# Hybrid attention and recurrence layer with product-key expert routing

A Trainium2 kernel in Tile, and a series of changes to it. Each change is traced through the code, then its result is given.

The kernel projects queries, keys, values and recurrence inputs with matmuls on operands split into a high and a low F32R part, and normalises the mixed result into hT. Much of the other work is written as Python generators held in sides; each tick() lets them issue some more instructions between weight groups, and Tile orders all instructions by the tiles that they touch. Routing takes the sixteen best of fifty candidate key pairs for each head, spreads the gates into Gs, sends them to the DRAM tile Gd and builds index lists A and B. Expert activations go to the DRAM tiles Ad, through dense tiles or through fetched rows. The loop over order fetches value rows, gates and activations for each list entry, accumulates the value rows weighted by gate times activation in the eight PSUM banks yb, and finish normalises and stores each half.

## The inputs

The reference program's inputs, by name, type and shape:

~~~text
x: float32 [1, 256, 2048]
positions: int32 [1, 256]
w_in: float32 [1, 2048, 5120]
conv_w: float32 [1, 4, 1024]
conv_b: float32 [1, 1024]
rg_w_a: float32 [1, 8, 128, 128]
rg_b_a: float32 [1, 1024]
rg_w_x: float32 [1, 8, 128, 128]
rg_b_x: float32 [1, 1024]
lru_lambda: float32 [1, 1024]
gn_attn: float32 [1, 1024]
gn_rec: float32 [1, 1024]
w_out: float32 [1, 2048, 2048]
ln1_g: float32 [1, 2048]
ln1_b: float32 [1, 2048]
peer_wq: float32 [1, 2048, 2048]
peer_keys1: float32 [1, 128, 128]
peer_keys2: float32 [1, 128, 128]
peer_u: float32 [1, 16384, 2048]
peer_v: float32 [1, 16384, 2048]
ln2_g: float32 [1, 2048]
ln2_b: float32 [1, 2048]
~~~

## The kernel

This version passes the check below. Parts that the changes do not touch are left out, as marked.

~~~python
import math
from contextlib import ExitStack
import numpy as np
import concourse.bass as bass
import concourse.tile as tile
from concourse import mybir
from concourse._compat import with_exitstack
F32 = mybir.dt.float32
F32R = mybir.dt.float32r
F16 = mybir.dt.float16
I32 = mybir.dt.int32
U32 = mybir.dt.uint32
AF = mybir.ActivationFunctionType
ALU = mybir.AluOpType
AX = mybir.AxisListType
PSUM = bass.MemoryType.PSUM
P = 128
D = 2048
ND = D // P
T = 256
NT = T // P
H = 8
HD = 128
KTOP = 16
NK = 128
ALPHA = 2.0 ** 0.25
EPS = 1e-5
EPS_SCALED = EPS / math.sqrt(2.0)
MASK = -1e30
LOWEST = -3.0e38
CAND = [(a, b) for a in range(KTOP) for b in range(KTOP) if (a + 1) * (b + 1) <= KTOP]
NCAND = len(CAND)
CSEG = []
for _a in range(5):
    CSEG.append((sum((KTOP // (i + 1)) for i in range(_a)), _a, 1, KTOP // (_a + 1)))
CSEG.append((CSEG[-1][0] + CSEG[-1][3], 5, 3, 2))
CSEG.append((CSEG[-1][0] + 6, 8, 8, 1))
V_CONVW, V_CONVB, V_BA, V_BX, V_LAM, V_GNA, V_GNR, V_G1, V_B1 = 0, 32, 40, 48, 56, 64, 72, 80, 96
NVEC = 112
TWO_PI = 2.0 * math.pi
TURN_SCALE = float(np.nextafter(np.float32(TWO_PI), np.float32(0)))
PIECE_LOG = (20, 9, -2)
RND = 1.5 * 2.0 ** 23
GATE_SCALE = 2.0 ** 15
D0 = 48
LISTS = {"A": (0, D0, 28, 9, 38), "B": (D0, NK, 45, 16, 62)}
WQ_EVERY, WQ_TICK = 1000, 2
U_EVERY, U_TICK, C_TICK, MIX_SPAN, M_EVERY, F_EVERY = 1000, 4, 2.4, 1.0, -6, 2
L_TICK, M_TICK, PAIR_FETCH = 0.5, 2.0, (2, 2, 0, 4)
START = [(0, 0, 256), (1, 0, 512), (0, 256, 512), (1, 512, 1024), (0, 512, 1024)]
QUIET = 3
SLOT_WAIT, PACE_1 = 2.0, 1.0
TAIL_POOL = (4, 6, 8, 10)
V_KEYS = (0.8, 0.83)
STAGED = 80
CHOICE = [(0, None), (1, None), (2, 0), (3, 0), (2, 1), (3, 1)]
PRE, HOTS, ROWS = 0, 4, 5
RAWS, HIS, LOS = 4, 4, 3
SEND_RATE, SEND_RATE_1 = 1.2, 0.12
def _turn_parts(scale):
    f = (scale / TWO_PI) % 1.0
    if f > 0.5:
        f -= 1.0
    hi = round(f * 2.0 ** 12) / 2.0 ** 12
    mid = round((f - hi) * 2.0 ** 24) / 2.0 ** 24
    lo = f - hi - mid
    return hi, mid, lo
@with_exitstack
def hybrid_layer_kernel(ctx: ExitStack, tc: tile.TileContext, t):
    nc = tc.nc
    dve, act, pool, pe = nc.vector, nc.scalar, nc.gpsimd, nc.tensor
    const = ctx.enter_context(tc.tile_pool(name="const", bufs=1))
    big = ctx.enter_context(tc.tile_pool(name="big", bufs=1))
    stream = ctx.enter_context(tc.tile_pool(name="stream", bufs=3))
    psum = ctx.enter_context(tc.tile_pool(name="psum", bufs=8, space=PSUM))
    dram = ctx.enter_context(tc.tile_pool(name="dram", bufs=1, space=bass.MemoryType.DRAM))
    in_order = tc.keep_in_program_order
    def bank(name):
        return psum.tile([P, 512], F32, tag="ps", name=name)
    sides = []
    def side(gen, rate=None):
        sides.append([gen, 0.0, rate])
    def tick(n=1.0):
        for s in list(sides):
            s[1] += n if s[2] is None else s[2]
            while s[1] > 0:
                c = next(s[0], None)
                if c is None:
                    sides.remove(s)
                    break
                s[1] -= c
    def flush():
        while sides:
            tick()
    def load(src):
        raw = stream.tile([P, 1024], F32, tag="raw", name="raw", bufs=RAWS)
        nc.sync.dma_start(raw, src)
        return raw
    def weights(src, eng=None):
        return split(load(src), eng)
    def split(raw, eng=None):
        hi = stream.tile([P, 1024], F32R, tag="hi", name="hi", bufs=HIS)
        lo = stream.tile([P, 1024], F32R, tag="lo", name="lo", bufs=LOS)
        act.copy(hi, raw)
        (eng or dve).tensor_sub(lo, raw, hi.bitcast(F32))
        return hi, lo
    def mm3(out, ah, al, bh, bl, start, stop):
        pe.matmul(out, ah, bh, start=start, stop=False)
        pe.matmul(out, al, bh, start=False, stop=False)
        pe.matmul(out, ah, bl, start=False, stop=stop)
    xhl = big.tile([P, ND, 2, T], F32R, tag="act", name="xhl")
    def load_x(u, raw, d0=0, d1=4):
        r3 = raw.rearrange("p (d t) -> p d t", d=4)[:, d0:d1]
        hi = xhl[:, 4 * u + d0:4 * u + d1, 0, :]
        act.copy(hi, r3)
        dve.tensor_sub(xhl[:, 4 * u + d0:4 * u + d1, 1, :], r3, hi.bitcast(F32))
    def start(w):
        raws = [stream.tile([P, 1024], F32, tag="raw", name="raw", bufs=RAWS) for _ in range(2)]
        hi = stream.tile([P, 1024], F32R, tag="hi", name="hi", bufs=HIS)
        lo = stream.tile([P, 1024], F32R, tag="lo", name="lo", bufs=LOS)
        for x, c0, c1 in START:
            nc.sync.dma_start(raws[x][:, c0:c1], (t["xT"][0], w)[x][:, c0:c1])
        for x, c0, c1 in START:
            if x == 0:
                load_x(0, raws[0], c0 // T, c1 // T)
            else:
                act.copy(hi[:, c0:c1], raws[1][:, c0:c1])
                dve.tensor_sub(lo[:, c0:c1], raws[1][:, c0:c1], hi[:, c0:c1].bitcast(F32))
        return hi, lo
    front = ExitStack()
    misc = front.enter_context(tc.tile_pool(name="misc", bufs=1))
    small = front.enter_context(tc.tile_pool(name="small", bufs=2))
    fr = front.enter_context(tc.tile_pool(name="front", bufs=1))
    def f8(shape, name, dt=F32):
        return fr.tile(shape, dt, tag="f8", name=name, bufs=11)
    ident = const.tile([P, P], F32, name="ident")
    identr = const.tile([P, P], F32R, name="identr")
    vec = const.tile([P, NVEC], F32, name="vec")
    keysT = const.tile([P, 2, NK], F32, name="keysT")
    iota = const.tile([P, NK], F32, name="iota")
    pidx = const.tile([P, 1], F32, name="pidx")
    mult_c = misc.tile([P, 384], F32, name="mult_c")
    bias_c = misc.tile([P, 384], F32, name="bias_c")
    pos_i = misc.tile([P, NT], I32, name="pos_i")
    freq = misc.tile([P, 64], F32, name="freq")
    rope = misc.tile([P, 2, NT, 2, 2, 64], F32, name="rope")
    def setup():
# ... lines 148 to 160 left out
        pos_f = misc.tile([P, NT], F32, name="pos_f")
        dve.tensor_copy(pos_f, pos_i)
        RW = [P, NT, 64]
        ang, acc, piece, tr, rd, fine = (misc.tile(RW, F32, name=n) for n in
# ... lines 165 to 167 left out
        def wrap(x):
            dve.tensor_scalar(rd, x, RND, RND, op0=ALU.add, op1=ALU.subtract)
            dve.tensor_sub(x, x, rd)
# ... lines 171 to 197 left out
    def rsqrt(dst, src, scale, eps, post, pl, tag):
        w = list(src.shape)
        y = pl.tile(w, F32, tag=tag + "y", name="rs_y", bufs=1)
        q = pl.tile(w, F32, tag=tag + "q", name="rs_q", bufs=1)
        dve.tensor_scalar(y, src, scale, eps, op0=ALU.mult, op1=ALU.add)
        act.activation(q, y, AF.Sqrt, bias=0.0, scale=1.0)
        dve.reciprocal(dst, q)
        dve.tensor_tensor(q, dst, dst, op=ALU.mult)
        dve.tensor_tensor(q, q, y, op=ALU.mult)
        dve.tensor_scalar(q, q, -0.5 * post, 1.5 * post, op0=ALU.mult, op1=ALU.add)
        dve.tensor_tensor(dst, dst, q, op=ALU.mult)
# ... lines 209 to 211 left out
    def project(c, name):
        ps = [bank(f"{name}{i}") for i in range(NT)]
        for g in range(8):
            if c == 0 and g % 2 == 0 and g:
                load_x(g // 2, load(t["xT"][g // 2]))
            wh, wl = weights(t["w_qkv"][c, g]) if c or g else start(t["w_qkv"][c, g])
            for j in range(2):
                dt = 2 * g + j
                for i in range(NT):
                    mm3(ps[i], xhl[:, dt, 0, i * P:(i + 1) * P], xhl[:, dt, 1, i * P:(i + 1) * P],
                        wh[:, j * 512:(j + 1) * 512], wl[:, j * 512:(j + 1) * 512],
                        start=dt == 0, stop=dt == ND - 1)
            if c or g >= QUIET:
                tick()
        return ps
    def rotate(ps, which, half):
        dst = f8([P, 4, T], f"{'qk'[which]}T{half}")
        qkT[which, half] = dst
        rot = []
        for i in range(NT):
            src = ps[i].rearrange("p (h d) -> p h d", h=4)
            A = small.tile([P, 4, HD], F32, tag="ropeA", name="ropeA")
            B = small.tile([P, 4, HD], F32, tag="ropeB", name="ropeB", bufs=1)
            tab = rope[:, which, i]
            cos = tab[:, 0].rearrange("p a b -> p (a b)").unsqueeze(1).to_broadcast([P, 4, HD])
            dve.tensor_tensor(A, src, cos, op=ALU.mult)
            for s in range(2):
                dve.tensor_tensor(B[:, :, 64 * s:64 * s + 64], src[:, :, 64 - 64 * s:128 - 64 * s],
                                  tab[:, 1, s:s + 1, :].to_broadcast([P, 4, 64]), op=ALU.mult)
            dve.tensor_add(A, A, B)
            rot.append(A)
            yield 1
        for i in range(NT):
            tp = bank("rtp")
            for h in range(4):
                pe.transpose(tp[:, h * P:(h + 1) * P], rot[i][:, h, :], ident)
            act.copy(dst[:, :, i * P:(i + 1) * P], tp.rearrange("p (h d) -> p h d", h=4))
            yield 1
    PART = ((0, 128), (128, 384))
    def attend(half, ps):
# ... lines 252 to 257 left out
        for pair in range(2):
# ... lines 259 to 266 left out
            for h in hs:
                sc = scs[h]
                s = small.tile([P, 384], F32, tag="s", name="s")
                mx = small.tile([P, NT], F32, tag="mx", name="mx")
                p = small.tile([P, 384], F32, tag="p", name="p")
                den = small.tile([P, NT], F32, tag="den", name="den")
# ... lines 273 to 275 left out
                nmx = small.tile([P, NT], F32, tag="nmx", name="nmx")
# ... lines 277 to 289 left out
            for h in hs:
# ... lines 291 to 293 left out
                pT[h] = small.tile([P, 384], F32, tag="pT", name="pT")
# ... lines 295 to 308 left out
    def attn_mix():
        ssq = misc.tile([P, NT], F32, name="ssq")
        ra = misc.tile([P, NT], F32, name="ra")
# ... lines 312 to 322 left out
        for i in range(NT):
            for q in range(2):
# ... lines 325 to 327 left out
                raw = small.tile([P, 4, P], F32, tag="ropeA", name="mraw")
# ... lines 329 to 334 left out
    sp2 = const.tile([P, 8], F32, name="sp2")
    sp4 = const.tile([P, 8], F32, name="sp4")
    hb = const.tile([P, 16], F32, name="hb")
    ones = const.tile([P, P], F32, name="ones")
    def decay():
        lam = vec[:, V_LAM:V_LAM + 8]
        e1, e2, e3 = (misc.tile([P, 8], F32, name=n) for n in ("e1", "e2", "e3"))
# ... lines 342 to 364 left out
        dve.tensor_scalar(sp4, e1, -4.0, None, op0=ALU.mult)
    def pair(ps, wh, wl, sl, m, dt):
        if dt:
            pe.matmul(ps[:, 0:T], wl[:, sl], m[:, dt, 0, :], start=False, stop=False)
        pe.matmul(ps, wh[:, sl], m[:, dt].rearrange("p a t -> p (a t)"), start=dt == 0, stop=dt == ND - 1)
        if not dt:
            pe.matmul(ps[:, 0:T], wl[:, sl], m[:, dt, 0, :], start=False, stop=False)
    def triple(ps, wh, wl, sl, m, dt):
        pe.matmul(ps[:, 0:T], wh[:, sl], m[:, dt, 0, :], start=dt == 0, stop=False)
        pe.matmul(ps[:, 0:T], wh[:, sl], m[:, dt, 1, :], start=False, stop=False)
        pe.matmul(ps[:, 0:T], wl[:, sl], m[:, dt, 0, :], start=False, stop=dt == ND - 1)
    def fold(dst, ps, pl):
        tmp = pl.tile([P, T], F32, tag="fold", name="fold")
        act.copy(tmp, ps[:, T:2 * T])
        dve.tensor_tensor(dst, ps[:, 0:T], tmp, op=ALU.add)
    wg = f8([P, 2, 8, P], "wg")
    rg = {}
    def inputs_of(n, ps):
        xr = small.tile([P, T], F32, tag="xr", name="xr")
# ... lines 384 to 403 left out
        nt = small.tile([P, T], F32, tag="xr", name="nt")
# ... lines 405 to 418 left out
    def gate_of(n, ps):
        ge, rec, sqp = rg["ge"], rg["rec"], rg["sqp"]
        fold(ge[:, n, :], ps, small)
        act.activation(ge[:, n, :], ge[:, n, :], AF.Gelu_apprx_tanh, bias=0.0, scale=1.0)
        yield 1
        dve.tensor_tensor(rec[:, n, :], rec[:, n, :], ge[:, n, :], op=ALU.mult)
        act.activation(sqp[:, n, :], rec[:, n, :], AF.Square, bias=0.0, scale=1.0)
        yield 1
        if n == 7:
            yield from rec_mix()
    mixR = []
    def rec_mix():
# ... lines 431 to 434 left out
        rr = misc.tile([P, T], F32, name="rr")
# ... lines 436 to 445 left out
    def recur(ns):
        for n in ns:
            ps = bank("rec")
            for q in range(2):
                wh, wl = weights(t["w_rec"][n, q])
                for j in range(8):
                    pair(ps, wh, wl, slice(j * P, (j + 1) * P), xhl, 8 * q + j)
                tick()
            side(inputs_of(n, ps) if n < 8 else gate_of(n - 8, ps))
# ... lines 455 to 463 left out
            def both(ps=ps):
                yield from attend(1, ps)
                yield from attn_mix()
# ... lines 467 to 479 left out
    st = misc.tile([P, NT, 4, 6], F32, name="st")
# ... lines 481 to 500 left out
    def evac_out(nch):
        for i in range(NT):
            zc = z[i][:, nch * 512:(nch + 1) * 512]
            if nch < 3:
                dve.tensor_tensor(zc, zp[nch][i], zc, op=ALU.add)
                dve.bn_stats(st[:, i, nch, :], zc)
            else:
                dve.bn_stats(st[:, i, nch, :], zp[nch][i])
                act.copy(zc, zp[nch][i])
# ... lines 510 to 517 left out
    hT = big.tile([P, ND, 2, T], F32R, tag="act", name="hT")
    cf = []
    for i in range(NT):
        mv = small.tile([P, 2], F32, tag=f"mv{i}", name="mv")
        dve.bn_aggr(mv, st[:, i].rearrange("p a b -> p (a b)"))
        rs = small.tile([P, 1], F32, tag=f"rs{i}", name="rs")
        rsqrt(rs, mv[:, 1:2], 1.0, EPS_SCALED, 1.0, small, f"ln{i}")
        cf.append((mv[:, 0:1], rs))
    for q in range(4):
        for i in range(NT):
# ... lines 528 to 532 left out
            raw = small.tile([P, 4, P], F32, tag="ropeA", name="hraw")
            for j in range(4):
                dt = 4 * q + j
                act.activation(raw[:, j, :], tp[:, j * P:(j + 1) * P], AF.Identity,
                               bias=vec[:, V_B1 + dt:V_B1 + dt + 1], scale=vec[:, V_G1 + dt:V_G1 + dt + 1])
            hi = hT[:, 4 * q:4 * q + 4, 0, i * P:(i + 1) * P]
            dve.tensor_copy(hi, raw)
            dve.tensor_sub(hT[:, 4 * q:4 * q + 4, 1, i * P:(i + 1) * P], raw, hi.bitcast(F32))
    front.close()
    rt = ctx.enter_context(tc.tile_pool(name="route", bufs=1))
    gather = ctx.enter_context(tc.tile_pool(name="gather", bufs=ROWS))
    low = ExitStack()
    gpool = low.enter_context(tc.tile_pool(name="gpool", bufs=1))
    Gs = gpool.tile([P, NK, P], F32, name="Gs")
    Gd = dram.tile([NK, P, T], F32, name="Gd")
    sco = [gather.tile([P, 8, T], F32, tag="row", name=f"sco{x}") for x in range(2)]
    ex = gather.tile([P, 8, T], F32, tag="row", name="ex")
    eqs = gather.tile([P, 8, T], F32, tag="row", name="eqs")
    eqs = eqs.rearrange("p a b -> p (a b)")[:, 0:2 * KTOP * NCAND].rearrange("p (x k c) -> p x k c", x=2, k=KTOP)
    ex = ex.rearrange("p a b -> p (a b)")[:, 0:6 * P].rearrange("p (i c h k) -> p i c h k", i=NT, c=3, h=H)
    slot = rt.tile([P, 2, T], F16, name="slot")
    gate = rt.tile([P, 2, T], F16, name="gate")
    irep = rt.tile([P, NK, 4], F16, name="irep")
    iotab = rt.tile([P, NK], F16, name="iotab")
    upper = rt.tile([P, NK], F32, name="upper")
    pick = rt.tile([P, 4, P], F16, name="pick")
    quarter = rt.tile([P, 1], F32, name="quarter")
    def tables():
        pool.iota(irep, pattern=[[1, NK], [0, 4]], base=0, channel_multiplier=0,
                  allow_small_or_imprecise_dtypes=True)
        pool.tensor_copy(iotab, iota)
        pool.affine_select(upper, ones, pattern=[[1, NK]], compare_op=ALU.is_gt, fill=0.0, base=0,
                           channel_multiplier=-1)
        dve.tensor_scalar(quarter, pidx, 1.0 / 32.0, -15.5 / 32.0, op0=ALU.mult, op1=ALU.add)
        dve.tensor_scalar(quarter, quarter, RND, RND, op0=ALU.add, op1=ALU.subtract)
        m32 = rt.tile([P, 4, 32], F32, tag="qf", name="m32", bufs=2)
        pool.iota(m32, pattern=[[0, 4], [1, 32]], base=0, channel_multiplier=0,
# ... lines 570 to 574 left out
    def top16(vals, idx, s):
        dve.max(vals[:, 0:8], s)
        dve.max_index(idx[:, 0:8], vals[:, 0:8], s)
        dve.match_replace(s, vals[:, 0:8], s, LOWEST)
        dve.max(vals[:, 8:16], s)
        dve.max_index(idx[:, 8:16], vals[:, 8:16], s)
    def scores(gq, ps):
        r0 = 4 * (gq % 2)
        for j in range(4):
            qf = rt.tile([P, T], F32, tag="qf", name="qf", bufs=2)
            act.copy(qf, ps[j][:, 0:T])
            if j % 2 == 0:
                sc = bank("ks")
            for i in range(NT):
                c0 = (2 * (j % 2) + i) * NK
                pe.matmul(sc[:, c0:c0 + NK], qf[:, i * P:(i + 1) * P], keysT[:, j % 2, :], start=True, stop=True)
            if j % 2:
                act.copy(sco[gq // 2][:, r0 + j - 1:r0 + j + 1, :], sc.rearrange("p (j k) -> p j k", j=2))
                yield 0.1
        ready.add(gq)
    def choose(gq, half=None):
        r0 = 4 * (gq % 2)
        tiles = range(NT) if half is None else [half]
        G4 = len(tiles) * 2
        u = PACE_1 if half == 1 else 1.0
        vals = rt.tile([P, G4, 2, KTOP], F32, tag="vals", name="vals")
        idx = rt.tile([P, G4, 2, KTOP], U32, tag="idx", name="idx")
        for n, i in enumerate(tiles):
            for j in range(4):
                g4, f = 2 * n + j // 2, j % 2
                top16(vals[:, g4, f], idx[:, g4, f], sco[gq // 2][:, r0 + j, i * P:(i + 1) * P])
                yield 0.65 * u
        idf = rt.tile([P, G4, 2, KTOP], F32, tag="idf", name="idf")
        dve.tensor_copy(idf, idx)
        dve.tensor_scalar(idf[:, :, 0, :], idf[:, :, 0, :], float(NK), None, op0=ALU.mult)
        cs = rt.tile([P, G4, NCAND], F32, tag="cs", name="cs")
        ce = rt.tile([P, G4, NCAND], F32, tag="ce", name="ce")
        for dst, src in ((cs, vals), (ce, idf)):
            for off, a0, na, nb in CSEG:
                dve.tensor_tensor(dst[:, :, off:off + na * nb].rearrange("p h (a b) -> p h a b", a=na),
                                  src[:, :, 0, a0:a0 + na].unsqueeze(3).to_broadcast([P, G4, na, nb]),
                                  src[:, :, 1, 0:nb].unsqueeze(2).to_broadcast([P, G4, na, nb]), op=ALU.add)
            yield 0.8 * u
        top = rt.tile([P, G4, KTOP], F32, tag="top", name="top")
        pos = rt.tile([P, G4, KTOP], U32, tag="idx", name="pos")
        for g4 in range(G4):
            top16(top[:, g4], pos[:, g4], cs[:, g4])
            yield 0.55 * u
        pf = rt.tile([P, G4, KTOP], F32, tag="vals", name="pf")
        dve.tensor_copy(pf, pos)
        gt = rt.tile([P, G4, KTOP], F32, tag="gt", name="gt")
        dve.tensor_tensor(gt, top, top[:, :, 0:1].to_broadcast([P, G4, KTOP]), op=ALU.subtract)
        act.activation(gt, gt, AF.Exp, bias=0.0, scale=1.0)
        eid = rt.tile([P, G4, KTOP], F32, tag="idf", name="eid")
        for g4 in range(G4):
            shp = [P, KTOP, NCAND]
            eq = eqs[:, g4 % 2]
            dve.tensor_tensor(eq, iota[:, 0:NCAND].unsqueeze(1).to_broadcast(shp),
                              pf[:, g4].unsqueeze(2).to_broadcast(shp), op=ALU.is_equal)
            yield 0.9 * u
            dve.tensor_tensor(eq, eq, ce[:, g4, :].unsqueeze(1).to_broadcast(shp), op=ALU.mult)
            yield 0.9 * u
            dve.tensor_reduce(eid[:, g4], eq, axis=AX.X, op=ALU.add)
            yield 0.9 * u
        den = rt.tile([P, G4], F32, tag="gden", name="gden")
        dve.tensor_reduce(den, gt, axis=AX.X, op=ALU.add)
        dve.tensor_scalar(den, den, ALPHA / GATE_SCALE, None, op0=ALU.mult)
        dve.reciprocal(den, den)
        for n, i in enumerate(tiles):
            hs = slice(2 * gq, 2 * gq + 2)
            g2 = slice(2 * n, 2 * n + 2)
            dve.tensor_tensor(ex[:, i, 2, hs], gt[:, g2], den[:, g2].unsqueeze(2).to_broadcast([P, 2, KTOP]),
                              op=ALU.mult)
            dve.tensor_scalar(ex[:, i, 0, hs], eid[:, g2], 1.0 / NK, -63.5 / NK, op0=ALU.mult, op1=ALU.add)
            dve.tensor_scalar(ex[:, i, 0, hs], ex[:, i, 0, hs], RND, RND, op0=ALU.add, op1=ALU.subtract)
            dve.scalar_tensor_tensor(ex[:, i, 1, hs], ex[:, i, 0, hs], -float(NK), eid[:, g2],
                                     op0=ALU.mult, op1=ALU.add)
        yield 0.7 * len(tiles) * u
    def slots(i):
        yield SLOT_WAIT * (1.0 if i == 0 else PACE_1)
        tp = bank("stp")
        for c in range(3):
            pe.transpose(tp[:, c * P:(c + 1) * P], ex[:, i, c].rearrange("p h k -> p (h k)"), ident)
        sl = slice(i * P, (i + 1) * P)
        act.copy(slot[:, :, sl], tp[:, 0:256].rearrange("p (a t) -> p a t", a=2))
        act.copy(gate[:, 0, sl], tp[:, 256:384])
        dve.tensor_sub(gate[:, 1, sl], tp[:, 256:384], gate[:, 0, sl])
        yield 0.8
    G_SHAPE = [P, NK, 4]
    done = set()
    def across(x):
        return x.unsqueeze(1).to_broadcast(G_SHAPE)
    def spread(half, staged):
        wait = []
        stage = []
        def finish():
# ... lines 671 to 677 left out
            if t0 < staged:
                if t0 % 16 == 0:
                    stage.append(gather.tile([P, NK, 16], F32, tag="row", name="stage"))
# ... lines 681 to 685 left out
        for t0 in range(0, P, 4):
            sl = slice(half * P + t0, half * P + t0 + 4)
            oa = rt.tile(G_SHAPE, F16, tag="ta", name="oa", bufs=HOTS)
            ob = rt.tile(G_SHAPE, F16, tag="tb", name="ob", bufs=HOTS)
# ... lines 690 to 693 left out
            dve.tensor_tensor(ob, irep, across(slot[:, 1, sl]), op=ALU.is_equal)
            if len(wait) > HOTS - 2:
                finish()
            yield 0.7
            parts = []
            for x in range(2):
                pt = rt.tile(G_SHAPE, F16, tag=f"tp{x}", name=f"part{x}", bufs=HOTS)
                dve.tensor_tensor(pt, oa, across(gate[:, x, sl]), op=ALU.mult)
                parts.append(pt)
            wait.append((t0, oa, ob, parts))
# ... lines 704 to 707 left out
        for n, x in enumerate(stage):
            act.copy(Gs[:, :, 16 * n:16 * n + 16], x)
    def send(half):
        for c in range(0, NK, 8):
            in_order(act.dma_start(
                Gd[c:c + 8, :, half * P:(half + 1) * P].rearrange("i p t -> p i t"), Gs[:, c:c + 8, :]))
            yield 1.0
        done.add(("sent", half))
    lists = {}
    for which, (lo, hi, t0_end, t1_start, tiles) in LISTS.items():
        lists[which] = dict(lo=lo, hi=hi, t0_end=t0_end, t1_start=t1_start, tiles=tiles,
                            idx=const.tile([P, tiles], I32, name=f"lidx{which}"),
                            valid=const.tile([P, tiles], F32, name=f"valid{which}"))
    idx4 = const.tile([P, 4, lists["B"]["tiles"]], I32, name="idx4")
    bad = const.tile([P, 8], F32, name="bad")
    flag = const.tile([P, 1], I32, name="flag")
    def listing(which):
        L = lists[which]
        lo, hi, TL = L["lo"], L["hi"], L["tiles"]
        C = hi - lo
        cls = rt.tile([P, 3, C], F32, tag="cls", name="cls")
        run = rt.tile([P, 3, C], F32, tag="run", name="run")
        pp = rt.tile([P, 2, C], F32, tag="pp", name="pp")
# ... lines 731 to 737 left out
        tot = rt.tile([P, 4], F32, tag="tot", name="tot")
# ... lines 739 to 744 left out
        base = rt.tile([P, 8], F32, tag="base", name="base")
# ... lines 746 to 762 left out
        atb = rt.tile([P, C], F16, tag="atb", name="atb")
        pkb = rt.tile([P, C], F16, tag="pkb", name="pkb")
# ... lines 765 to 771 left out
        def finish():
            c0, om, ok = wait.pop(0)
            for j in range(4):
                pe.matmul(lp[:, 0:2 * TL], om[:, :, j], ok[:, :, :, j].rearrange("p a k -> p (a k)"),
                          start=c0 + j == 0, stop=c0 + j == C - 1)
        for c0 in range(0, C, 4):
            sl = slice(c0, c0 + 4)
            shp = [P, TL, 4]
            om = rt.tile(G_SHAPE, F16, tag="ta", name="om", bufs=HOTS)
            eq = rt.tile(shp, F16, tag="tb", name="eqk", bufs=HOTS)
            ok = rt.tile([P, 2, TL, 4], F16, tag="tp0", name="ok", bufs=HOTS)
# ... lines 783 to 785 left out
            dve.tensor_scalar(ok[:, 1], eq, pidx, None, op0=ALU.mult)
            wait.append((c0, om, ok))
            if len(wait) > 1:
                finish()
            yield 1.0
        finish()
        yield 1.0
        lf = rt.tile([P, 2, TL], F32, tag="cls", name="lf")
        act.copy(lf, lp[:, 0:2 * TL].rearrange("p (a k) -> p a k", a=2))
        if which == "B":
            lfb = rt.tile([P, 2, TL], F16, tag="atb", name="lfb")
# ... lines 797 to 801 left out
            q4 = rt.tile([P, 4, 2, TL], F32, tag="run", name="q4")
# ... lines 803 to 809 left out
    def route():
        yield from tables()
        for gq, half in CHOICE:
            while gq not in ready:
                yield 2.6
            yield from choose(gq, half)
            if half is not None and (gq, half) == max(x for x in CHOICE if x[1] == half):
                yield from slots(half)
                if half == 0:
                    cnt["ps"] = bank("count")
                    done.add("chosen")
                    yield from spread(0, 0)
                    side(send(0), SEND_RATE)
        yield from spread(1, STAGED)
        yield from listing("B")
        side(send(1), SEND_RATE_1)
        yield from listing("A")
        for c in range(1, 6):
            dve.tensor_tensor(bad[:, 0:1], bad[:, 0:1], bad[:, c:c + 1], op=ALU.max)
        dve.tensor_copy(flag, bad[:, 0:1])
        while ("sent", 1) not in done:
            yield 2.6
    cnt = {}
    ready = set()
    unit = 0
    def relief(every):
        nonlocal unit
        unit += 1
        return None if (unit % abs(every) == 0) == (every > 0) else pool
    side(route())
    for gq in range(4):
        ps = [bank(f"q{j}") for j in range(4)]
        for g in range(8):
            wh, wl = weights(t["wq"][gq, g], relief(WQ_EVERY))
            for d in range(2):
                for j in range(4):
                    triple(ps[j], wh, wl, slice(d * 512 + j * P, d * 512 + (j + 1) * P), hT, 2 * g + d)
            tick(WQ_TICK)
        side(scores(gq, ps))
    Ad = {"A": dram.tile([D0, P, T], F32, name="AdA"),
          "B": dram.tile([lists["B"]["tiles"], P, T], F32, name="AdB")}
    halves = [[i for i in range(NT) if (k < lists["B"]["t0_end"], k >= lists["B"]["t1_start"])[i]]
              for k in range(lists["B"]["tiles"])]
    def project_u(ps, wh, wl, q, hv):
        for j in range(8):
            sl = slice(j * P, (j + 1) * P)
            dt = 8 * q + j
            if len(hv) == 2:
                triple(ps, wh, wl, sl, hT, dt)
            else:
                ts = slice(hv[0] * P, (hv[0] + 1) * P)
                if dt:
                    pe.matmul(ps[:, 0:P], wl[:, sl], hT[:, dt, 0, ts], start=False, stop=False)
                pe.matmul(ps[:, 0:T], wh[:, sl], hT[:, dt, :, ts], start=dt == 0, stop=dt == ND - 1)
                if not dt:
                    pe.matmul(ps[:, 0:P], wl[:, sl], hT[:, dt, 0, ts], start=False, stop=False)
    def activate(ps, dst, hv):
        av = rt.tile([P, T], F32, tag="av", name="av", bufs=3)
        if len(hv) == 2:
            act.activation(av, ps[:, 0:T], AF.Gelu_apprx_tanh, bias=0.0, scale=1.0)
            act.dma_start(dst, av)
        else:
            tmp = rt.tile([P, P], F32, tag="half", name="half", bufs=2)
            act.copy(tmp, ps[:, P:T])
            dve.tensor_tensor(tmp, ps[:, 0:P], tmp, op=ALU.add)
            act.activation(av[:, 0:P], tmp, AF.Gelu_apprx_tanh, bias=0.0, scale=1.0)
            act.dma_start(dst[:, hv[0] * P:(hv[0] + 1) * P], av[:, 0:P])
    def dense(k, every):
        ps = bank("u")
        for q in range(2):
            wh, wl = weights(t["u"][k, q], relief(every))
            project_u(ps, wh, wl, q, (0, 1))
            if q == 0:
                turn()
            if "B" in done and len(todo) > 4 * len(order) - 4 * AHEAD:
                fetch(1)
            tick(M_TICK if "A" in done else U_TICK if "chosen" in done else C_TICK)
        activate(ps, Ad["A"][k], (0, 1))
    fetched = {}
    todo = []
    def fetch(n=1):
        while n and todo:
            k, b = todo.pop(0)
            if b == 0:
                fetched[k] = gather.tile([P, D], F32, tag="row", name="ug")
            in_order(pool.indirect_dma_start(
                out=fetched[k][:, b * 512:(b + 1) * 512], out_offset=None, in_=t["un"],
                in_offset=bass.IndirectOffsetOnAxis(ap=idx4[:, b, k:k + 1], axis=0)))
            n -= 1
    def listed(k):
        ps = bank("u")
        src = fetched.pop(k).rearrange("p (b x j) -> p x b j", b=4, x=ND)
        for q in range(2):
            raw = stream.tile([P, 1024], F32, tag="raw", name="raw", bufs=RAWS)
# ... lines 904 to 911 left out
    def listed_pair(k):
# ... lines 913 to 916 left out
        for q in range(4):
            raw = stream.tile([P, 1024], F32, tag="raw", name="raw", bufs=RAWS)
# ... lines 919 to 932 left out
        av = rt.tile([P, T], F32, tag="av", name="av", bufs=3)
# ... lines 934 to 936 left out
    def turn():
        while turned:
            k, ts, av = turned.pop(0)
            tp = bank("tp")
            for x in range(2):
                pe.transpose(tp[:, x * P:(x + 1) * P], av[:, x * P:(x + 1) * P], ident)
            at = rt.tile([P, T], F32, tag="av", name="at", bufs=3)
            act.copy(at, tp[:, 0:T])
            act.dma_start(Ad["B"][k:k + 2].rearrange("k p t -> p k t")[:, :, ts],
                          at.rearrange("p (k t) -> p k t", k=2))
    def spaced(a, b):
        return [x for _, _, x in sorted([((i + 0.5) / len(a), 0, x) for i, x in enumerate(a)] +
                                        [((i + 0.5) / len(b), 1, x) for i, x in enumerate(b)], key=lambda y: y[:2])]
    def by_class(t0_end, t1_start, tiles, a=1.0, b=1.0):
        keyed = [((k + 0.5) / t1_start * a, k) for k in range(t1_start)]
        keyed += [((k + 0.5) / (t0_end - t1_start) * b, t1_start + k) for k in range(t0_end - t1_start)]
        return keyed + [((k + 0.5) / (tiles - t0_end), t0_end + k) for k in range(tiles - t0_end)]
# ... lines 954 to 964 left out
    AHEAD = ROWS - 1
# ... lines 966 to 969 left out
    while "B" not in done:
        tick(U_TICK)
    fetch(max(0, 4 * AHEAD - (4 * len(order) - len(todo))))
    for x in spaced(units, [("dense", x) for x in range(k, D0)]):
        if x[0] == "dense":
            dense(x[1], M_EVERY)
        elif len(x) == 1:
            listed(x[0])
        else:
            listed_pair(x[0])
    turn()
    flush()
    low.close()
    vp = ctx.enter_context(tc.tile_pool(name="vp", bufs=1))
    identw = vp.tile([P, 4, P], F32R, name="identw")
    in_order(pool.memset(identw.bitcast(F32), 0.0))
    in_order(pool.tensor_copy(identw[:, 0, :], ident))
    yb = [[bank(f"y{i}{j}") for j in range(4)] for i in range(NT)]
    for i in range(NT):
        for j in range(4):
            for m in range(4):
                for hl in range(2):
                    first = m == 0 and hl == 0
                    pe.matmul(yb[i][j] if first else yb[i][j][:, m * P:(m + 1) * P],
                              hT[:, 4 * j + m, hl, i * P:(i + 1) * P],
                              identw.rearrange("p a b -> p (a b)") if first else identr, start=first, stop=False)
    fin = vp.tile([P, 4, D], F32, tag="fin", name="fin", bufs=1)
    for r in range(2):
        in_order(nc.sync.dma_start(fin[:, 2 + r, :], t["ln2"][r].partition_broadcast(P)))
    keyed = []
    for which, L in lists.items():
        keyed += [(key, which, k) for key, k in by_class(L["t0_end"], L["t1_start"], L["tiles"], *V_KEYS)]
    order = [(which, k) for _, which, k in sorted(keyed)]
    def users(which, k):
        L = lists[which]
        return [i for i in range(NT) if (k < L["t0_end"], k >= L["t1_start"])[i]]
    final = [max(n for n, (which, k) in enumerate(order) if i in users(which, k)) for i in range(NT)]
    Grows = Gd.rearrange("i p t -> (i p) t")
    Arows = Ad["A"].rearrange("i p t -> (i p) t")
    st2 = rt.tile([P, NT, 4, 6], F32, name="st2")
    def finish(i, y):
        for m in range(4):
            dve.bn_stats(st2[:, i, m, :], y[m])
        mv = rt.tile([P, 2], F32, tag="mv2", name="mv2", bufs=2)
        dve.bn_aggr(mv, st2[:, i].rearrange("p a b -> p (a b)"))
        rs = rt.tile([P, 1], F32, tag="rs2", name="rs2", bufs=2)
        rsqrt(rs, mv[:, 1:2], 1.0, EPS_SCALED, 1.0, rt, "l2")
        for m in range(4):
            sl = slice(m * 512, (m + 1) * 512)
            dve.scalar_tensor_tensor(fin[:, i, sl], y[m], mv[:, 0:1], fin[:, 2, sl], op0=ALU.subtract, op1=ALU.mult)
        for m in (3, 0, 1, 2):
            sl = slice(m * 512, (m + 1) * 512)
            if m == 3:
                act.activation(fin[:, i, sl], fin[:, i, sl], AF.Copy, bias=0.0, scale=rs)
                pool.tensor_tensor(fin[:, i, sl], fin[:, i, sl], fin[:, 3, sl], op=ALU.add)
            else:
                dve.scalar_tensor_tensor(fin[:, i, sl], fin[:, i, sl], rs, fin[:, 3, sl], op0=ALU.mult, op1=ALU.add)
            nc.sync.dma_start(t["out"][i * P:(i + 1) * P, sl], fin[:, i, sl])
    for n, (which, k) in enumerate(order):
        L = lists[which]
        use = users(which, k)
        cols = slice(use[0] * P, (use[-1] + 1) * P)
        early = in_order if n < 8 else lambda x: x
        vr = gather.tile([P, D], F32, tag="row", name="vr")
        off = bass.IndirectOffsetOnAxis(ap=L["idx"][:, k:k + 1], axis=0)
        early(pool.indirect_dma_start(out=vr, out_offset=None, in_=t["v"], in_offset=off))
        gr = vp.tile([P, T], F32, tag="gr", name="gr", bufs=3)
        early(pool.indirect_dma_start(out=gr, out_offset=None, in_=Grows, in_offset=off))
        ar = vp.tile([P, T], F32, tag="ar", name="ar", bufs=3)
        if which == "A":
            early(pool.indirect_dma_start(out=ar, out_offset=None, in_=Arows, in_offset=off))
        else:
            nc.sync.dma_start(ar[:, cols], Ad["B"][k][:, cols])
        wr = vp.tile([P, T], F32, tag="wr", name="wr", bufs=2)
        dve.scalar_tensor_tensor(wr[:, cols], gr[:, cols], L["valid"][:, k:k + 1], ar[:, cols], op0=ALU.mult,
                                 op1=ALU.mult)
        wh = vp.tile([P, T], F32R, tag="vwh", name="vwh", bufs=2)
        wl = vp.tile([P, T], F32R, tag="vwl", name="vwl", bufs=2)
        act.copy(wh[:, cols], wr[:, cols])
        dve.tensor_sub(wl[:, cols], wr[:, cols], wh[:, cols].bitcast(F32))
        for c in range(2):
            vh, vl = split(vr[:, c * 1024:(c + 1) * 1024], pool if 2 * (len(order) - n) - c in TAIL_POOL else None)
            for i in use:
                ts = slice(i * P, (i + 1) * P)
                for j in range(2):
                    mm3(yb[i][2 * c + j], wh[:, ts], wl[:, ts], vh[:, j * 512:(j + 1) * 512],
                        vl[:, j * 512:(j + 1) * 512], start=False, stop=n == final[i])
        for i in range(NT):
            if n == final[i] - 4:
                warm = rt.tile([P, 1], F32, tag="warm", name="warm", bufs=2)
                act.activation(warm, ident[:, 0:1], AF.Sqrt, bias=0.0, scale=1.0)
            if n == final[i]:
                finish(i, yb[i])
    need = nc.values_load(flag[0:1, 0:1], min_val=0, max_val=1)
    with tc.If(need > 0):
# ... lines 1065 to 1076 left out
        with tc.For_i(0, NK, 1) as it:
# ... lines 1078 to 1081 left out
            wr = vp.tile([P, T], F32, tag="wr", name="dwr", bufs=2)
            act.activation(wr, ps[:, 0:T], AF.Gelu_apprx_tanh, bias=0.0, scale=1.0)
            gr = vp.tile([P, T], F32, tag="gr", name="dgr", bufs=3)
            nc.sync.dma_start(gr, Gd[bass.ds(it, 1)].rearrange("a p d -> (a p) d"))
            dve.tensor_tensor(wr, wr, gr, op=ALU.mult)
            vr = gather.tile([P, D], F32, tag="row", name="dvr")
# ... lines 1088 to 1110 left out
    def cols512(a):
        n = a.shape[1] // 512
        return a.reshape(8, 2, P, n, 512).transpose(3, 0, 2, 1, 4).reshape(n, 8, P, 1024)
# ... lines 1114 to 1120 left out
    def cv(a):
        return a.reshape(-1, P).T
# ... lines 1123 to 1132 left out
def kernel(**inputs):
# ... lines 1134 to 1137 left out
    aps = {k: nc.dram_tensor(k, a.shape, mybir.dt.from_np(a.dtype), kind="ExternalInput").ap()
           for k, a in arrays.items()}
    aps["out"] = nc.dram_tensor("out", (T, D), F32, kind="ExternalOutput").ap()
# ... lines 1141 to 1146 left out
~~~

## The check

Each version is built for the chip and then run in the instruction-level simulator with its race detector on. The run must end, and the outputs must be finite and agree with the reference within bounds. A version can fail by a data race (a PSUM bank conflict among them), a semaphore race, a deadlock, NaN or inf, wrong values, a read of memory that it has not written, or a refusal by the build. The simulator fills memory that was never written with NaN and refuses most reads of bytes that still belong to an earlier tile. Tile gives a tile its slot at its first write; tiles of one tag take their slots in the order in which the code first writes them, while other ready work may be reordered; a deadlock over slots is found when the kernel is built.

## Change 1, to the kernel above

~~~diff
--- before.py
+++ after.py
@@ -45,11 +45,11 @@
 D0 = 48
 LISTS = {"A": (0, D0, 28, 9, 38), "B": (D0, NK, 45, 16, 62)}
 WQ_EVERY, WQ_TICK = 1000, 2
-U_EVERY, U_TICK, C_TICK, MIX_SPAN, M_EVERY, F_EVERY = 1000, 4, 2.4, 1.0, -6, 2
+U_EVERY, U_TICK, C_TICK, MIX_SPAN, M_EVERY, F_EVERY = 1000, 4, 2.4, 1.0, 1, 2
 L_TICK, M_TICK, PAIR_FETCH = 0.5, 2.0, (2, 2, 0, 4)
 START = [(0, 0, 256), (1, 0, 512), (0, 256, 512), (1, 512, 1024), (0, 512, 1024)]
 QUIET = 3
-SLOT_WAIT, PACE_1 = 2.0, 1.0
+SLOT_WAIT = 4
 TAIL_POOL = (4, 6, 8, 10)
 V_KEYS = (0.8, 0.83)
 STAGED = 80
@@ -547,8 +547,6 @@
     Gd = dram.tile([NK, P, T], F32, name="Gd")
     sco = [gather.tile([P, 8, T], F32, tag="row", name=f"sco{x}") for x in range(2)]
     ex = gather.tile([P, 8, T], F32, tag="row", name="ex")
-    eqs = gather.tile([P, 8, T], F32, tag="row", name="eqs")
-    eqs = eqs.rearrange("p a b -> p (a b)")[:, 0:2 * KTOP * NCAND].rearrange("p (x k c) -> p x k c", x=2, k=KTOP)
     ex = ex.rearrange("p a b -> p (a b)")[:, 0:6 * P].rearrange("p (i c h k) -> p i c h k", i=NT, c=3, h=H)
     slot = rt.tile([P, 2, T], F16, name="slot")
     gate = rt.tile([P, 2, T], F16, name="gate")
@@ -596,14 +594,13 @@
         r0 = 4 * (gq % 2)
         tiles = range(NT) if half is None else [half]
         G4 = len(tiles) * 2
-        u = PACE_1 if half == 1 else 1.0
         vals = rt.tile([P, G4, 2, KTOP], F32, tag="vals", name="vals")
         idx = rt.tile([P, G4, 2, KTOP], U32, tag="idx", name="idx")
         for n, i in enumerate(tiles):
             for j in range(4):
                 g4, f = 2 * n + j // 2, j % 2
                 top16(vals[:, g4, f], idx[:, g4, f], sco[gq // 2][:, r0 + j, i * P:(i + 1) * P])
-                yield 0.65 * u
+                yield 0.65
         idf = rt.tile([P, G4, 2, KTOP], F32, tag="idf", name="idf")
         dve.tensor_copy(idf, idx)
         dve.tensor_scalar(idf[:, :, 0, :], idf[:, :, 0, :], float(NK), None, op0=ALU.mult)
@@ -614,12 +611,12 @@
                 dve.tensor_tensor(dst[:, :, off:off + na * nb].rearrange("p h (a b) -> p h a b", a=na),
                                   src[:, :, 0, a0:a0 + na].unsqueeze(3).to_broadcast([P, G4, na, nb]),
                                   src[:, :, 1, 0:nb].unsqueeze(2).to_broadcast([P, G4, na, nb]), op=ALU.add)
-            yield 0.8 * u
+            yield 0.8
         top = rt.tile([P, G4, KTOP], F32, tag="top", name="top")
         pos = rt.tile([P, G4, KTOP], U32, tag="idx", name="pos")
         for g4 in range(G4):
             top16(top[:, g4], pos[:, g4], cs[:, g4])
-            yield 0.55 * u
+            yield 0.55
         pf = rt.tile([P, G4, KTOP], F32, tag="vals", name="pf")
         dve.tensor_copy(pf, pos)
         gt = rt.tile([P, G4, KTOP], F32, tag="gt", name="gt")
@@ -627,15 +624,15 @@
         act.activation(gt, gt, AF.Exp, bias=0.0, scale=1.0)
         eid = rt.tile([P, G4, KTOP], F32, tag="idf", name="eid")
         for g4 in range(G4):
-            shp = [P, KTOP, NCAND]
-            eq = eqs[:, g4 % 2]
-            dve.tensor_tensor(eq, iota[:, 0:NCAND].unsqueeze(1).to_broadcast(shp),
-                              pf[:, g4].unsqueeze(2).to_broadcast(shp), op=ALU.is_equal)
-            yield 0.9 * u
-            dve.tensor_tensor(eq, eq, ce[:, g4, :].unsqueeze(1).to_broadcast(shp), op=ALU.mult)
-            yield 0.9 * u
-            dve.tensor_reduce(eid[:, g4], eq, axis=AX.X, op=ALU.add)
-            yield 0.9 * u
+            for s8 in range(0, KTOP, 4):
+                shp = [P, 4, NCAND]
+                eq = rt.tile(shp, F32, tag="eq", name="eq", bufs=2)
+                dve.tensor_tensor(eq, iota[:, 0:NCAND].unsqueeze(1).to_broadcast(shp),
+                                  pf[:, g4, s8:s8 + 4].unsqueeze(2).to_broadcast(shp), op=ALU.is_equal)
+                dve.tensor_tensor(eq, eq, ce[:, g4, :].unsqueeze(1).to_broadcast(shp), op=ALU.mult)
+                yield 0.55
+                dve.tensor_reduce(eid[:, g4, s8:s8 + 4], eq, axis=AX.X, op=ALU.add)
+                yield 0.28
         den = rt.tile([P, G4], F32, tag="gden", name="gden")
         dve.tensor_reduce(den, gt, axis=AX.X, op=ALU.add)
         dve.tensor_scalar(den, den, ALPHA / GATE_SCALE, None, op0=ALU.mult)
@@ -649,16 +646,17 @@
             dve.tensor_scalar(ex[:, i, 0, hs], ex[:, i, 0, hs], RND, RND, op0=ALU.add, op1=ALU.subtract)
             dve.scalar_tensor_tensor(ex[:, i, 1, hs], ex[:, i, 0, hs], -float(NK), eid[:, g2],
                                      op0=ALU.mult, op1=ALU.add)
-        yield 0.7 * len(tiles) * u
+        yield 0.7 * len(tiles)
     def slots(i):
-        yield SLOT_WAIT * (1.0 if i == 0 else PACE_1)
         tp = bank("stp")
         for c in range(3):
             pe.transpose(tp[:, c * P:(c + 1) * P], ex[:, i, c].rearrange("p h k -> p (h k)"), ident)
         sl = slice(i * P, (i + 1) * P)
         act.copy(slot[:, :, sl], tp[:, 0:256].rearrange("p (a t) -> p a t", a=2))
+        rest = rt.tile([P, P], F32, tag="qf", name="rest", bufs=2)
         act.copy(gate[:, 0, sl], tp[:, 256:384])
-        dve.tensor_sub(gate[:, 1, sl], tp[:, 256:384], gate[:, 0, sl])
+        dve.tensor_sub(rest, tp[:, 256:384], gate[:, 0, sl])
+        act.copy(gate[:, 1, sl], rest)
         yield 0.8
     G_SHAPE = [P, NK, 4]
     done = set()
@@ -835,7 +833,7 @@
     def relief(every):
         nonlocal unit
         unit += 1
-        return None if (unit % abs(every) == 0) == (every > 0) else pool
+        return None if unit % every == 0 else pool
     side(route())
     for gq in range(4):
         ps = [bank(f"q{j}") for j in range(4)]
~~~

The change drops the eqs row tile and has choose build eid in four-rank pieces through a new rt tag eq, removes the pacing factor u and the wait at the head of slots, routes the slots remainder through a tile rest under tag qf, and simplifies relief with M_EVERY at 1. Two things are to be checked: whether the eq pieces fill all of eid before ex is computed, and whether rest finds a free qf slot.

`KTOP` is 16, so `range(0, KTOP, 4)` gives s8 = 0, 4, 8 and 12, and each pass reduces a [P, 4, 50] piece into `eid[:, g4, s8:s8 + 4]`. Four pieces fill the 16 ranks of one g4, and the outer loop covers all G4 rows, 4 or 2 of them. The compare, the multiply and the reduce of a piece are Vector instructions on one tile; with two eq slots, the third piece takes the slot that the first piece's reduce frees. Every `ex` line that reads `eid[:, g2]` is issued after the loop, so Tile makes it follow all these writes.

Tag qf has two slots. m32 is local to `tables()`, which route completes first. Sixteen qf tiles follow in scores, each read by two matmuls, and `ready.add(gq)` is the last line there. Route passes `while gq not in ready` for gq 3 before either `slots` call. So `rest`, 512 bytes in a slot of 1024, inherits bytes whose readers all stand earlier, and `act.copy(gate[:, 1, sl], rest)` frees it again.

Verdict: it passes the check.

Result: the version passed the check.

## Change 2, to the kernel above

~~~diff
--- before.py
+++ after.py
@@ -45,11 +45,11 @@
 D0 = 48
 LISTS = {"A": (0, D0, 28, 9, 38), "B": (D0, NK, 45, 16, 62)}
 WQ_EVERY, WQ_TICK = 1000, 2
-U_EVERY, U_TICK, C_TICK, MIX_SPAN, M_EVERY, F_EVERY = 1000, 4, 2.4, 1.0, -6, 2
+U_EVERY, U_TICK, C_TICK, MIX_SPAN, M_EVERY, F_EVERY = 1000, 4, 2.4, 1.0, 1, 2
 L_TICK, M_TICK, PAIR_FETCH = 0.5, 2.0, (2, 2, 0, 4)
 START = [(0, 0, 256), (1, 0, 512), (0, 256, 512), (1, 512, 1024), (0, 512, 1024)]
 QUIET = 3
-SLOT_WAIT, PACE_1 = 2.0, 1.0
+SLOT_WAIT = 4
 TAIL_POOL = (4, 6, 8, 10)
 V_KEYS = (0.8, 0.83)
 STAGED = 80
@@ -596,14 +596,13 @@
         r0 = 4 * (gq % 2)
         tiles = range(NT) if half is None else [half]
         G4 = len(tiles) * 2
-        u = PACE_1 if half == 1 else 1.0
         vals = rt.tile([P, G4, 2, KTOP], F32, tag="vals", name="vals")
         idx = rt.tile([P, G4, 2, KTOP], U32, tag="idx", name="idx")
         for n, i in enumerate(tiles):
             for j in range(4):
                 g4, f = 2 * n + j // 2, j % 2
                 top16(vals[:, g4, f], idx[:, g4, f], sco[gq // 2][:, r0 + j, i * P:(i + 1) * P])
-                yield 0.65 * u
+                yield 0.65
         idf = rt.tile([P, G4, 2, KTOP], F32, tag="idf", name="idf")
         dve.tensor_copy(idf, idx)
         dve.tensor_scalar(idf[:, :, 0, :], idf[:, :, 0, :], float(NK), None, op0=ALU.mult)
@@ -614,12 +613,12 @@
                 dve.tensor_tensor(dst[:, :, off:off + na * nb].rearrange("p h (a b) -> p h a b", a=na),
                                   src[:, :, 0, a0:a0 + na].unsqueeze(3).to_broadcast([P, G4, na, nb]),
                                   src[:, :, 1, 0:nb].unsqueeze(2).to_broadcast([P, G4, na, nb]), op=ALU.add)
-            yield 0.8 * u
+            yield 0.8
         top = rt.tile([P, G4, KTOP], F32, tag="top", name="top")
         pos = rt.tile([P, G4, KTOP], U32, tag="idx", name="pos")
         for g4 in range(G4):
             top16(top[:, g4], pos[:, g4], cs[:, g4])
-            yield 0.55 * u
+            yield 0.55
         pf = rt.tile([P, G4, KTOP], F32, tag="vals", name="pf")
         dve.tensor_copy(pf, pos)
         gt = rt.tile([P, G4, KTOP], F32, tag="gt", name="gt")
@@ -631,11 +630,11 @@
             eq = eqs[:, g4 % 2]
             dve.tensor_tensor(eq, iota[:, 0:NCAND].unsqueeze(1).to_broadcast(shp),
                               pf[:, g4].unsqueeze(2).to_broadcast(shp), op=ALU.is_equal)
-            yield 0.9 * u
+            yield 0.9
             dve.tensor_tensor(eq, eq, ce[:, g4, :].unsqueeze(1).to_broadcast(shp), op=ALU.mult)
-            yield 0.9 * u
+            yield 0.9
             dve.tensor_reduce(eid[:, g4], eq, axis=AX.X, op=ALU.add)
-            yield 0.9 * u
+            yield 0.9
         den = rt.tile([P, G4], F32, tag="gden", name="gden")
         dve.tensor_reduce(den, gt, axis=AX.X, op=ALU.add)
         dve.tensor_scalar(den, den, ALPHA / GATE_SCALE, None, op0=ALU.mult)
@@ -649,9 +648,9 @@
             dve.tensor_scalar(ex[:, i, 0, hs], ex[:, i, 0, hs], RND, RND, op0=ALU.add, op1=ALU.subtract)
             dve.scalar_tensor_tensor(ex[:, i, 1, hs], ex[:, i, 0, hs], -float(NK), eid[:, g2],
                                      op0=ALU.mult, op1=ALU.add)
-        yield 0.7 * len(tiles) * u
+        yield 0.7 * len(tiles)
     def slots(i):
-        yield SLOT_WAIT * (1.0 if i == 0 else PACE_1)
+        yield SLOT_WAIT
         tp = bank("stp")
         for c in range(3):
             pe.transpose(tp[:, c * P:(c + 1) * P], ex[:, i, c].rearrange("p h k -> p (h k)"), ident)
@@ -835,7 +834,7 @@
     def relief(every):
         nonlocal unit
         unit += 1
-        return None if (unit % abs(every) == 0) == (every > 0) else pool
+        return None if unit % every == 0 else pool
     side(route())
     for gq in range(4):
         ps = [bank(f"q{j}") for j in range(4)]
@@ -982,8 +981,8 @@
     low.close()
     vp = ctx.enter_context(tc.tile_pool(name="vp", bufs=1))
     identw = vp.tile([P, 4, P], F32R, name="identw")
-    in_order(pool.memset(identw.bitcast(F32), 0.0))
-    in_order(pool.tensor_copy(identw[:, 0, :], ident))
+    pool.memset(identw.bitcast(F32), 0.0)
+    pool.tensor_copy(identw[:, 0, :], ident)
     yb = [[bank(f"y{i}{j}") for j in range(4)] for i in range(NT)]
     for i in range(NT):
         for j in range(4):
@@ -995,7 +994,7 @@
                               identw.rearrange("p a b -> p (a b)") if first else identr, start=first, stop=False)
     fin = vp.tile([P, 4, D], F32, tag="fin", name="fin", bufs=1)
     for r in range(2):
-        in_order(nc.sync.dma_start(fin[:, 2 + r, :], t["ln2"][r].partition_broadcast(P)))
+        tc.keep_in_program_order(nc.sync.dma_start(fin[:, 2 + r, :], t["ln2"][r].partition_broadcast(P)))
     keyed = []
     for which, L in lists.items():
         keyed += [(key, which, k) for key, k in by_class(L["t0_end"], L["t1_start"], L["tiles"], *V_KEYS)]
@@ -1014,9 +1013,8 @@
         dve.bn_aggr(mv, st2[:, i].rearrange("p a b -> p (a b)"))
         rs = rt.tile([P, 1], F32, tag="rs2", name="rs2", bufs=2)
         rsqrt(rs, mv[:, 1:2], 1.0, EPS_SCALED, 1.0, rt, "l2")
-        for m in range(4):
-            sl = slice(m * 512, (m + 1) * 512)
-            dve.scalar_tensor_tensor(fin[:, i, sl], y[m], mv[:, 0:1], fin[:, 2, sl], op0=ALU.subtract, op1=ALU.mult)
+        shift = rt.tile([P, 1], F32, tag="sh2", name="shift", bufs=2)
+        dve.scalar_tensor_tensor(shift, mv[:, 0:1], -1.0, rs, op0=ALU.mult, op1=ALU.mult)
         for m in (3, 0, 1, 2):
             sl = slice(m * 512, (m + 1) * 512)
             if m == 3:
~~~

The change fixes the pacing constants, simplifies relief, takes the program-order hold off the two Pool writes of identw, and in finish replaces the loop that centres y[m] into fin with a per-row shift. Two things are to be checked: whether the identw matmuls read it only after both memset and copy, and whether fin[:, i, sl] holds values derived from y[m] when the last loop reads it.

The memset writes all of identw, the copy then overwrites `identw[:, 0, :]`, and the matmuls read the tile afterwards in the code. The two writes overlap and the reads overlap both, so Tile's dependencies put copy after memset and matmul after copy. The program-order hold is not needed for that, and this place stands.

fin is [P, 4, D]. The two ln2 loads fill rows 2 and 3. Rows 0 and 1 had one first writer, the `scalar_tensor_tensor` from `y[m]` and `fin[:, 2, sl]`, which is now gone. The replacement writes only shift, which no later line reads.

The loop `for m in (3, 0, 1, 2)` then starts with `act.activation(fin[:, i, sl], fin[:, i, sl], AF.Copy, bias=0.0, scale=rs)`, whose input has never been written. vp was opened straight after `low.close()` gave back gpool, and fin lies on bytes that Gs held. So the read meets the contents of an earlier tile and is refused. A chip would store leftovers scaled by `rs` plus row 3 of fin, since y now enters the output only through `rs`.

Verdict: it reads memory that it has not written, or goes out of bounds.

Result: the version read memory that it had not written, or went out of bounds.

~~~text
RuntimeError: Attempt to read data for sbuf tensor fin_14014 (id: 1926) accessed memory that's potentially conflicting with
  - Gs_3263 (line 546, id: 519)
~~~

## Change 3, on top of change 1

~~~diff
--- before.py
+++ after.py
@@ -44,14 +44,11 @@
 GATE_SCALE = 2.0 ** 15
 D0 = 48
 LISTS = {"A": (0, D0, 28, 9, 38), "B": (D0, NK, 45, 16, 62)}
-WQ_EVERY, WQ_TICK = 1000, 2
-U_EVERY, U_TICK, C_TICK, MIX_SPAN, M_EVERY, F_EVERY = 1000, 4, 2.4, 1.0, 1, 2
+WQ_EVERY, WQ_TICK = 1000, 2.2
+U_EVERY, U_TICK, C_TICK, MIX_SPAN, M_EVERY, F_EVERY = 1000, 4, 2.6, 1.0, 1, 2
 L_TICK, M_TICK, PAIR_FETCH = 0.5, 2.0, (2, 2, 0, 4)
-START = [(0, 0, 256), (1, 0, 512), (0, 256, 512), (1, 512, 1024), (0, 512, 1024)]
-QUIET = 3
-SLOT_WAIT = 4
 TAIL_POOL = (4, 6, 8, 10)
-V_KEYS = (0.8, 0.83)
+V_KEYS = (0.75, 0.82)
 STAGED = 80
 CHOICE = [(0, None), (1, None), (2, 0), (3, 0), (2, 1), (3, 1)]
 PRE, HOTS, ROWS = 0, 4, 5
@@ -109,24 +106,12 @@
         pe.matmul(out, al, bh, start=False, stop=False)
         pe.matmul(out, ah, bl, start=False, stop=stop)
     xhl = big.tile([P, ND, 2, T], F32R, tag="act", name="xhl")
-    def load_x(u, raw, d0=0, d1=4):
-        r3 = raw.rearrange("p (d t) -> p d t", d=4)[:, d0:d1]
-        hi = xhl[:, 4 * u + d0:4 * u + d1, 0, :]
+    def load_x(u):
+        raw = load(t["xT"][u])
+        hi = xhl[:, 4 * u:4 * u + 4, 0, :]
+        r3 = raw.rearrange("p (d t) -> p d t", d=4)
         act.copy(hi, r3)
-        dve.tensor_sub(xhl[:, 4 * u + d0:4 * u + d1, 1, :], r3, hi.bitcast(F32))
-    def start(w):
-        raws = [stream.tile([P, 1024], F32, tag="raw", name="raw", bufs=RAWS) for _ in range(2)]
-        hi = stream.tile([P, 1024], F32R, tag="hi", name="hi", bufs=HIS)
-        lo = stream.tile([P, 1024], F32R, tag="lo", name="lo", bufs=LOS)
-        for x, c0, c1 in START:
-            nc.sync.dma_start(raws[x][:, c0:c1], (t["xT"][0], w)[x][:, c0:c1])
-        for x, c0, c1 in START:
-            if x == 0:
-                load_x(0, raws[0], c0 // T, c1 // T)
-            else:
-                act.copy(hi[:, c0:c1], raws[1][:, c0:c1])
-                dve.tensor_sub(lo[:, c0:c1], raws[1][:, c0:c1], hi[:, c0:c1].bitcast(F32))
-        return hi, lo
+        dve.tensor_sub(xhl[:, 4 * u:4 * u + 4, 1, :], r3, hi.bitcast(F32))
     front = ExitStack()
     misc = front.enter_context(tc.tile_pool(name="misc", bufs=1))
     small = front.enter_context(tc.tile_pool(name="small", bufs=2))
@@ -212,17 +197,16 @@
     def project(c, name):
         ps = [bank(f"{name}{i}") for i in range(NT)]
         for g in range(8):
-            if c == 0 and g % 2 == 0 and g:
-                load_x(g // 2, load(t["xT"][g // 2]))
-            wh, wl = weights(t["w_qkv"][c, g]) if c or g else start(t["w_qkv"][c, g])
+            if c == 0 and g % 2 == 0:
+                load_x(g // 2)
+            wh, wl = weights(t["w_qkv"][c, g])
             for j in range(2):
                 dt = 2 * g + j
                 for i in range(NT):
                     mm3(ps[i], xhl[:, dt, 0, i * P:(i + 1) * P], xhl[:, dt, 1, i * P:(i + 1) * P],
                         wh[:, j * 512:(j + 1) * 512], wl[:, j * 512:(j + 1) * 512],
                         start=dt == 0, stop=dt == ND - 1)
-            if c or g >= QUIET:
-                tick()
+            tick()
         return ps
     def rotate(ps, which, half):
         dst = f8([P, 4, T], f"{'qk'[which]}T{half}")
~~~

The change removes start, START and QUIET so that project loads xT and weights whole and ticks after every group, raises WQ_TICK and C_TICK, drops SLOT_WAIT, and sets V_KEYS to (0.75, 0.82). Two things are to be checked: whether load_x(u) writes both halves of xhl for every dt before mm3 reads them, and whether final[i] still marks the last matmul into yb[i] under the new order.

`load_x(u)` runs at g = 0, 2, 4 and 6, so u is 0 to 3, and each call writes dt 4u to 4u + 3: index 0 by `act.copy`, index 1 by `dve.tensor_sub`. Groups g = 2u and 2u + 1 use dt = 2g + j, which is the same four values. Both writes are issued before these matmuls, so Tile makes `mm3` wait for them. The call holds one of four raw slots until its two readers finish. `tick()` now runs after all eight groups at c = 0 instead of five, so no generator already in sides has advanced less when `project` returns.

`by_class` yields every k once, 38 for A and 62 for B, and final is computed from the same sorted order that the loop walks. With keys 0.75 and 0.82, the last entry using half 0 is B's k = 44, at 0.806; the last using half 1 is B's k = 61, at 0.971. In the loop, matmuls into `yb[i]` are issued only for i in use, and `finish(i, yb[i])` comes after those of entry `final[i]`.

Verdict: it passes the check.

Result: the version passed the check.

## Change 4, on top of change 3

~~~diff
--- before.py
+++ after.py
@@ -1011,15 +1011,14 @@
         L = lists[which]
         use = users(which, k)
         cols = slice(use[0] * P, (use[-1] + 1) * P)
-        early = in_order if n < 8 else lambda x: x
         vr = gather.tile([P, D], F32, tag="row", name="vr")
         off = bass.IndirectOffsetOnAxis(ap=L["idx"][:, k:k + 1], axis=0)
-        early(pool.indirect_dma_start(out=vr, out_offset=None, in_=t["v"], in_offset=off))
+        pool.indirect_dma_start(out=vr, out_offset=None, in_=t["v"], in_offset=off)
         gr = vp.tile([P, T], F32, tag="gr", name="gr", bufs=3)
-        early(pool.indirect_dma_start(out=gr, out_offset=None, in_=Grows, in_offset=off))
+        pool.indirect_dma_start(out=gr, out_offset=None, in_=Grows, in_offset=off)
         ar = vp.tile([P, T], F32, tag="ar", name="ar", bufs=3)
         if which == "A":
-            early(pool.indirect_dma_start(out=ar, out_offset=None, in_=Arows, in_offset=off))
+            pool.indirect_dma_start(out=ar, out_offset=None, in_=Arows, in_offset=off)
         else:
             nc.sync.dma_start(ar[:, cols], Ad["B"][k][:, cols])
         wr = vp.tile([P, T], F32, tag="wr", name="wr", bufs=2)
@@ -1030,7 +1029,7 @@
         act.copy(wh[:, cols], wr[:, cols])
         dve.tensor_sub(wl[:, cols], wr[:, cols], wh[:, cols].bitcast(F32))
         for c in range(2):
-            vh, vl = split(vr[:, c * 1024:(c + 1) * 1024], pool if 2 * (len(order) - n) - c in TAIL_POOL else None)
+            vh, vl = split(vr[:, c * 1024:(c + 1) * 1024])
             for i in use:
                 ts = slice(i * P, (i + 1) * P)
                 for j in range(2):
~~~

The change takes the program-order hold off the Pool gathers of the first eight list tiles in the loop over order, and leaves the low part of every split of vr to the Vector engine. Two things are to be checked: whether the vr, gr and ar gathers, free to be reordered, get their slots without a cycle of waits, and whether the reads through Grows and Arows follow the writes of Gd and Ad["A"].

Each entry takes one of five row slots for vr and one of three for gr and for ar. A row slot is freed by the splits of the entry five back, gr and ar by the product that forms wr three entries back, wr, wh and wl by readers two entries back. An entry's two splits take hi from four slots and lo from three, freed by earlier matmuls. Every wait therefore points to an earlier split or entry, and a gather is placed only once its slot's previous readers are placed. The earliest unfinished entry can always proceed; dropping a program-order hold adds no wait. Moving the splits' `tensor_sub` to Vector changes no slot.

Grows and Arows are views of the DRAM tiles Gd and `Ad["A"]`. Gd receives sixteen stores per half from send, and `flush()` empties sides before that loop is written. The stores of dense, made in activate, also stand earlier. The gathers read these tiles, so Tile makes them wait on the stores' semaphores, whose full count means landed data.

Verdict: it passes the check.

Result: the version passed the check.
